# A change to a kernel

A Trainium2 kernel in raw Bass. Each change is traced through the code before it is run; then its result is given, and at the end why.

## The inputs

From the reference program:

~~~python
D_MODEL = 1024
BATCH = 1
SEQ = 256
DEPTH = 2
HEAD_DIM = 64
MOBA_HEADS = 8
DSA_HEADS = 8
MOBA_BLOCK = 256
MOBA_TOPK = 3
MOBA_QCHUNK = 32
DSA_TOPK = 256
DSA_QBLOCK = 128
IDX_HEADS = 4
IDX_DIM = 64
REL_BUCKETS = 32
REL_MAX_DIST = 1024
MLA_HEADS = 16
MLA_Q_RANK = 384
MLA_KV_RANK = 256
MLA_NOPE = 64
MLA_ROPE = 32
MLA_V = 64
MLA_QK = MLA_NOPE + MLA_ROPE
MLA_QBLOCK = 128
ROPE_BASE = 10000.0
D_FF_DENSE = 2816
N_EXPERTS = 8
TOP_K = 2
D_FF_EXPERT = 3584
EPS = 1e-6
EVEN_IN_SIZES = [MOBA_HEADS * HEAD_DIM] * 3 + [DSA_HEADS * HEAD_DIM] * 3 + [IDX_HEADS * IDX_DIM, IDX_DIM, IDX_HEADS]
D_IN_EVEN = sum(EVEN_IN_SIZES)
ODD_IN_SIZES = [MLA_Q_RANK, MLA_KV_RANK, MLA_ROPE]
D_IN_ODD = sum(ODD_IN_SIZES)
kernel_name = "hybrid_moba_dsa_mla_moe"
_drawn_inputs = setup_inputs
def setup_inputs(seed: int = 0) -> dict:
    key = jax.random.key(seed)
    ks = iter(jax.random.split(key, 40))
    f32 = jnp.float32
    def w(shape, fan_in):
        return jax.random.normal(next(ks), shape, f32) * (fan_in ** -0.5)
    def gain(shape):
        return 1.0 + 0.1 * jax.random.normal(next(ks), shape, f32)
    NE = (DEPTH + 1) // 2
    NO = DEPTH // 2
    return {
        "x": jax.random.normal(next(ks), (BATCH, SEQ, D_MODEL), f32),
        "rel_bias": 0.5 * jax.random.normal(next(ks), (REL_BUCKETS, MOBA_HEADS + DSA_HEADS), f32),
        "mix_norm_e": gain((NE, D_MODEL)),
        "w_in_e": w((NE, D_MODEL, D_IN_EVEN), D_MODEL),
        "moba_q_norm": gain((NE, HEAD_DIM)),
        "moba_k_norm": gain((NE, HEAD_DIM)),
        "dsa_q_norm": gain((NE, HEAD_DIM)),
        "dsa_k_norm": gain((NE, HEAD_DIM)),
        "w_out_e": w((NE, (MOBA_HEADS + DSA_HEADS) * HEAD_DIM, D_MODEL), (MOBA_HEADS + DSA_HEADS) * HEAD_DIM),
        "ffn_norm_e": gain((NE, D_MODEL)),
        "w_gate_e": w((NE, D_MODEL, D_FF_DENSE), D_MODEL),
        "w_up_e": w((NE, D_MODEL, D_FF_DENSE), D_MODEL),
        "w_down_e": w((NE, D_FF_DENSE, D_MODEL), D_FF_DENSE),
        "mix_norm_o": gain((NO, D_MODEL)),
        "w_in_o": w((NO, D_MODEL, D_IN_ODD), D_MODEL),
        "q_a_norm": gain((NO, MLA_Q_RANK)),
        "kv_a_norm": gain((NO, MLA_KV_RANK)),
        "w_uq": w((NO, MLA_Q_RANK, MLA_HEADS * MLA_QK), MLA_Q_RANK),
        "w_ukv": w((NO, MLA_KV_RANK, MLA_HEADS * (MLA_NOPE + MLA_V)), MLA_KV_RANK),
        "mla_q_norm": gain((NO, MLA_QK)),
        "mla_k_norm": gain((NO, MLA_QK)),
        "w_out_o": w((NO, MLA_HEADS * MLA_V, D_MODEL), MLA_HEADS * MLA_V),
        "ffn_norm_o": gain((NO, D_MODEL)),
        "w_router": w((NO, D_MODEL, N_EXPERTS), D_MODEL),
        "b_router": 0.01 * jax.random.normal(next(ks), (NO, N_EXPERTS), f32),
        "w_gate_o": w((NO, N_EXPERTS, D_MODEL, D_FF_EXPERT), D_MODEL),
        "w_up_o": w((NO, N_EXPERTS, D_MODEL, D_FF_EXPERT), D_MODEL),
        "w_down_o": w((NO, N_EXPERTS, D_FF_EXPERT, D_MODEL), D_FF_EXPERT),
    }
def setup_inputs(seed=0):
    import zlib
    import numpy as np
    out = dict(_drawn_inputs(seed))
    spreads = {}
    factors = {}
    for name, (base, spread) in spreads.items():
        noise = np.random.default_rng([zlib.crc32(name.encode()), seed]).standard_normal(out[name].shape)
        drawn = base * np.exp(spread * noise) if base else spread * noise
        out[name] = __import__('jax').numpy.asarray(drawn.astype(out[name].dtype))
    for name, factor in factors.items():
        out[name] = (out[name] * factor).astype(out[name].dtype)
    return out
~~~

## The kernel

This version passes the check below. Parts that the changes do not touch are left out, as marked.

~~~python
import concourse.bass as bass
from concourse import mybir
from contextlib import ExitStack
P = 128
S = 256
TT = S // P
D = 1024
DC = D // P
HD = 64
NH = 16
IDXH = 4
BUCKETS = 32
# ... lines 13 to 15 left out
NE = 8
FFE = 3584
# ... lines 18 to 24 left out
K_LOW = 960
K_ALL = 1024
LOG = 384
RAW = 7
STG = 6
LEAD = 3
ELEAD = 4
CW = 2048
NT = 512
G_MIX_E, G_FFN_E, G_MIX_O, G_FFN_O, G_QA, G_KVA, G_HEAD, G_MLA, G_ROWS = 0, 8, 16, 24, 32, 35, 37, 41, 43
# ... lines 35 to 37 left out
DOWN = 4 * FE_TILES
EXPERT_CHUNKS = DOWN + FFE // P // 2
PAIR_CHUNKS = 2 * EXPERT_CHUNKS
DOWN_L = 2 * DOWN
DOWN_TURNS = "LLLSLLSLLSLLSLLSLLLS" + 8 * "S"
LARGE_END = DOWN_L + DOWN_TURNS.rindex("L") + 1
PICK_AT, TURN_AT, GATHER_AT = 16, 24, DOWN_L + 8
HALF = P // 2
PAIRS = NE // 2
GROUPS = 4
GH = NH // GROUPS
def hybrid_trunk(nc, x, rel_bias, mix_norm_e, w_in_e, moba_q_norm, moba_k_norm, dsa_q_norm,
# ... lines 50 to 75 left out
    C_MOE = len(chunks)
    with ExitStack() as ctx:
        sems = {}
        def sem(name):
            if name not in sems:
                sems[name] = ctx.enter_context(nc.semaphore(name))
            return sems[name]
        def sb(name, shape, dt=f32):
            return ctx.enter_context(nc.sbuf_tensor(name, shape, dt))
        raw = sb("raw", [P, RAW, CW])
        raw_base = nc.sbuf_base - 4 * RAW * CW
        w_hi = sb("w_hi", [P, STG, CW], f32r)
        w_lo = nc.alloc_sbuf_tensor_at("w_lo", [P, RAW, CW], f32r, offset=raw_base)
        X = sb("X", [P, TT, D])
# ... lines 90 to 94 left out
        st = sb("st", [P, 96])
# ... lines 96 to 158 left out
        e_hi, z = place(z0, "e_hi", [P, FFE // P, P], f32r)
        e_lo, z = place(z, "e_lo", [P, FFE // P, P], f32r)
        es, z = place(z, "es", [P, FFE // P, P], f32r)
        sge, z = place(z, "sge", [P, 2, NT])
        he, z = place(z, "he", [P, 2, NT])
        y_hi, z = place(z, "y_hi", [P, D], f32r)
        y_lo, z = place(z, "y_lo", [P, D], f32r)
# ... lines 166 to 170 left out
        backT, z = place(z, "backT", [P, S], f32r)
        back_s, z = place(z, "back_s", [P, S], f32r)
# ... lines 173 to 175 left out
        PS = ctx.enter_context(nc.psum_tensor("PS", [P, 8, NT], f32))
        bias_dram = nc.dram_tensor("bias_scratch", [16, LOG], f32)
        raw_full = [sem(f"raw_full{i}") for i in range(RAW)]
        hi_done, lo_done, mm_done = sem("hi_done"), sem("lo_done"), sem("mm_done")
# ... lines 180 to 188 left out
        def units(k, done, late):
            return [u for u in range(FE_TILES) if done(u) + late + u % 2 == k]
# ... lines 191 to 203 left out
        def pair_chunk(k):
            if k < DOWN_L - 8:
                return k // 8 % 2 == 1, 8 * (k // 16) + k % 8
            if k < DOWN_L:
                return k >= DOWN_L - 4, DOWN - 4 + k % 4
# ... lines 209 to 214 stand in the diff
        block = ctx.enter_context(nc.Block())
        @block.sync
        def _(sp):
            for half in range(2):
                cols = slice(half * NT, (half + 1) * NT)
                sp.dma_start(X[:, :, cols], x[0].rearrange("(t p) d -> p t d", p=P)[:, :, cols])\
                    .then_inc(sem(f"x_in{half}"), 16)
            for c, src in enumerate(chunks):
                if c == 2:
                    sp.dma_start(cst[:, P:K_ALL], consts[:, P:K_ALL]).then_inc(sem("cst_in"), 16)
                    sp.dma_start(bias_in[:, 0:LOG], buckets).then_inc(sem("buckets_in"), 16)
                    sp.dma_start(bias_in[0:BUCKETS, LOG:LOG + 16], rel_bias).then_inc(sem("buckets_in"), 16)
                if c >= RAW:
                    sp.wait_ge(mm_done, c - RAW + 1)
                k, n = src.shape[1], src.shape[2]
                sp.dma_start(raw[:, c % RAW, 0:k * n].rearrange("p (k n) -> p k n", k=k), src)\
                    .then_inc(raw_full[c % RAW], 16)
            def expert_chunk(i, k, e, kl):
                slot = (C_MOE + k) % RAW
                sp.wait_ge(mm_done, C_MOE + k - RAW + 1 + i * EXPERT_CHUNKS)
# ... lines 235 to 237 left out
                elif kl < DOWN:
                    w = (w_gate_o, w_up_o)[kl // 2 % 2]
                    src = w[0][bass.ds(e, 1), (kl % 2) * 512:(kl % 2) * 512 + 512, FFE - NT:FFE]
# ... lines 241 to 244 left out
                sp.dma_start(raw[:, slot, :].rearrange("p (k n) -> p k n", k=src.shape[1]), src)\
                    .then_inc(raw_full[slot], 16)
            def expert_weights(i, e):
                for k in range(EXPERT_CHUNKS):
                    expert_chunk(i, k, e, k)
            def order_of(p):
                return sp.value_load(order[0:1, bass.ds(p, 1)], min_val=0, max_val=NE - 1)
            def pair_weights(p, k0, large_e, small_e):
                for k in range(k0, PAIR_CHUNKS):
                    small, kl = pair_chunk(k)
                    expert_chunk(2 * p, k, small_e if small else large_e, kl)
            for k in range(8):
                expert_chunk(0, k, 0, k)
            sp.wait_ge(sem("order_set"), 1)
# ... lines 259 to 265 stand in the diff
                with sp.Fori(0, NE) as e:
                    tokens = sp.value_load(need[0:1, bass.ds(e, 1)], min_val=-S, max_val=S)
                    with sp.If(tokens > 0):
                        expert_weights(e + NE, sp.value_load(order[0:1, bass.ds(e, 1)], min_val=0, max_val=NE - 1))
                    with sp.Else():
# ... lines 271 to 279 stand in the diff
            def split(c):
                assert nsplit[0] == c
                nsplit[0] += 1
                act.wait_ge(raw_full[c % RAW], 16 * (c // RAW + 1))
                if c >= STG:
                    act.wait_ge(mm_done, c - STG + 1)
                n = chunks[c].shape[1] * chunks[c].shape[2]
                nc.scalar.activation(w_hi[:, c % STG, 0:n], raw[:, c % RAW, 0:n], ACT.Copy).then_inc(hi_done, 1)
# ... lines 288 to 290 left out
            def norm_evac(q, half):
                for c in (2 * half, 2 * half + 1):
                    act.wait_ge(sem("norm_t"), 4 * q + c + 1)
                    for d in range(2):
                        dc = 2 * c + d
                        nc.scalar.activation(a_hi[:, dc, :], PS[:, 4 + c, d * S:(d + 1) * S], ACT.Copy,
                                             scale=gain[:, 8 * q + dc:8 * q + dc + 1]).then_inc(sem("norm_hi"), 1)
            def norm_squares(q, half):
# ... lines 299 to 302 left out
                cols = slice(half * NT, (half + 1) * NT)
# ... lines 304 to 311 left out
            def pair_step(s):
# ... lines 313 to 317 left out
                if 2 <= s < NH // 2 + 2:
                    for h in (2 * s - 4, 2 * s - 3):
# ... lines 320 to 322 left out
                        nc.scalar.activation(pT[:, h % 2, :], PS[:, 6, 0:LOG], ACT.Copy).then_inc(sem("at_pt"), 1)
# ... lines 324 to 370 left out
            def qk_evac(m):
                for half in range(2):
                    act.wait_ge(sem("qk_tr"), 2 * m + half + 1)
                    bank = turn_bank(m, half)
# ... lines 375 to 380 left out
                    else:
                        pair, is_k = (m - 1) // 2, (m - 1) % 2
                        dst = (qT0, kT0)[is_k][:, 4 * pair + 2 * half:4 * pair + 2 * half + 2, :]
# ... lines 384 to 386 left out
            def squares(n):
                m = IN_TURN[n]
                act.wait_ge(mm_done, C_IN + 2 * n + 2)
# ... lines 390 to 393 left out
            def root(n):
                act.wait_ge(sem("qk_ms"), IN_TURN[n])
                nc.scalar.activation(st[:, 64:80], st[:, 48:64], ACT.Sqrt).then_inc(sem("qk_rt"), 1)
# ... lines 397 to 459 left out
            for k in range(4 * FF_TILES + 4):
                split_to(max(nsplit[0], C_FF + k + 1))
                if k % 4 == 3 and k // 4 < FF_TILES:
                    j = k // 4
                    w = FF_W[j]
                    act.wait_ge(mm_done, C_FF + 4 * j + (2 if j else 3))
# ... lines 466 to 483 left out
            def lat_evac(ds):
                for d in ds:
                    bank, off = ((4, 0), (4, S), (5, 0), (6, 0), (6, S))[d]
                    act.wait_ge(sem("lat_tr"), bank - 3)
                    nc.scalar.activation(lat_hi[:, d, :], PS[:, bank, off:off + S], ACT.Copy,
                                         scale=gain[:, G_QA + d:G_QA + d + 1]).then_inc(sem("lat_hi"), 1)
            act.wait_ge(mm_done, C_LAT + 2)
            for t in range(TT):
                nc.scalar.activation(sq1[:, t * QR:(t + 1) * QR], PS[:, t, 0:QR], ACT.Square,
                                     accum_out=st[:, 24 + t:25 + t]).then_inc(sem("lat_ss"), 1)
            act.wait_ge(sem("lat_ms"), 1)
            nc.scalar.activation(st[:, 34:36], st[:, 30:32], ACT.Sqrt).then_inc(sem("lat_rt"), 1)
            split_to(C_HEADS + 2)
            lat_evac((0, 1, 2))
            act.wait_ge(mm_done, C_LAT + 4)
            act.wait_ge(sem("norm_rc"), 3)
            for t in range(TT):
                nc.scalar.activation(sq1[:, TT * QR + t * KVR:TT * QR + (t + 1) * KVR], PS[:, 2 + t, 0:KVR], ACT.Square,
                                     accum_out=st[:, 26 + t:27 + t]).then_inc(sem("lat_ss"), 1)
                nc.scalar.activation(kpj[:, t * ROPE:(t + 1) * ROPE], PS[:, 2 + t, KVR:KVR + ROPE], ACT.Square,
                                     scale=nst[:, 2, 10 + t:11 + t],
                                     accum_out=st[:, 28 + t:29 + t]).then_inc(sem("lat_ss"), 1)
            act.wait_ge(sem("lat_ms"), 2)
            nc.scalar.activation(st[:, 36:38], st[:, 32:34], ACT.Sqrt).then_inc(sem("lat_rt"), 1)
            lat_evac((3, 4))
            split_to(C_HEADS + 3)
            def group_evac(g, half):
                for h in range(GH * g + 2 * half, GH * g + 2 * half + 2):
                    act.wait_ge(sem("grp_tr"), h + 1)
                    for s, col in enumerate((G_ROWS + 4, G_MLA + 1)):
                        nc.scalar.activation(qkT[0:QKD, h, s * S:(s + 1) * S], PS[0:QKD, 6 + h % 2, s * S:(s + 1) * S],
                                             ACT.Copy, scale=gain[0:QKD, col:col + 1]).then_inc(sem("grp_ev"), 1)
            for g in range(GROUPS):
                qb, kb = 2 * (2 * g % 3), 2 * ((2 * g + 1) % 3)
                kv = PS[:, kb:kb + 2, :].rearrange("p t (h n) -> p t h n", h=GH)
                act.wait_ge(mm_done, C_HEADS + 2 * g + 1)
# ... lines 520 to 525 left out
                act.wait_ge(mm_done, C_HEADS + 2 * g + 2)
                nc.scalar.activation(sq1[:, TT * QR:TT * QR + TT * GH * 64].rearrange("p (t h n) -> p t h n", t=TT, h=GH),
                                     kv[:, :, :, 0:64], ACT.Square).then_inc(sem("grp_sq"), 1)
                nc.scalar.activation(v1[:, :, g * GH * 64:(g + 1) * GH * 64].rearrange("p t (h n) -> p t h n", h=GH),
                                     kv[:, :, :, 64:128], ACT.Copy).then_inc(sem("v_read"), 1)
                act.wait_ge(sem("grp_ms"), g + 1)
                nc.scalar.activation(st[:, 64:80], st[:, 48:64], ACT.Sqrt).then_inc(sem("grp_rt"), 1)
# ... lines 533 to 541 left out
            split_to(C_MOE)
            def esplit(i, k):
                c = C_MOE + k
                act.wait_ge(raw_full[c % RAW], 16 * (c // RAW + 1) + i * (16 * EXPERT_CHUNKS // RAW))
                act.wait_ge(mm_done, c - STG + 1 + i * EXPERT_CHUNKS)
                nc.scalar.activation(w_hi[:, c % STG, :], raw[:, c % RAW, :], ACT.Copy).then_inc(hi_done, 1)
            def turned_half(half):
                act.wait_ge(sem("norm_t"), 12 + 2 * half + 1)
                nc.scalar.activation(xT[:, 4 * half:4 * half + 2, :], PS[:, 4 + 2 * half, :].rearrange("p (d t) -> p d t", d=2),
                                     ACT.Copy).then_inc(sem("xt_act"), 1)
            def gathered(n):
                for h in range(2):
                    act.wait_ge(sem("moe_gath"), 2 * n + h + 1)
                    nc.scalar.activation(a_hi[:, 4 * h:4 * h + 4, 0:P],
                                         PS[:, 4 + h, :].rearrange("p (d t) -> p d t", d=4), ACT.Copy)\
                        .then_inc(sem("moe_xhi"), 1)
            def gathered_small(p):
# ... lines 559 to 568 stand in the diff
                    if alone:
                        act.wait_ge(sem("moe_mul"), j - 1 + n * FE_TILES)
                    else:
                        act.wait_ge(sem("sm_tr"), j - 1 + n * FE_TILES)
                nc.scalar.activation(sge[:, j % 2, :], PS[:, gate_bank(j), :], ACT.Silu).then_inc(sem("moe_silu"), 1)
            def large_high(n, j):
                act.wait_ge(sem("moe_tr"), j + 1 + n * FE_TILES)
                nc.scalar.activation(e_hi[:, 4 * j:4 * j + 4, :],
                                     PS[:, 6 + j % 2, :].rearrange("p (d t) -> p d t", d=4), ACT.Copy)\
# ... lines 578 to 584 stand in the diff
                        large_gate(2 * p, p, j, large_gates(j), False)
                    for j in units(k, large_ups, 5):
                        large_high(p, j)
                    for j in units(k, small_ups, 5):
# ... lines 589 to 592 left out
                        nc.scalar.activation(gh[:, j % 2, :, :].rearrange("p u (f t) -> p u f t", f=4),
                                             PS[:, b:b + 2, :].rearrange("p u (f h t) -> p u f h t", f=4, h=2)[:, :, :, 1, :],
                                             ACT.Copy).then_inc(sem("sm_low"), 1)
# ... lines 596 to 598 left out
                    for j in units(k, small_gates, 2):
                        act.wait_ge(mm_done, C_MOE + small_gates(j) + p * PAIR_CHUNKS)
                        act.wait_ge(sem("moe_tr"), j + 1 + p * FE_TILES)
                        nc.scalar.activation(sge[:, j % 2, :], PS[:, small_gate_bank(j), :], ACT.Copy).then_inc(sem("sm_eg"), 1)
                    for j in units(k, small_ups, 1):
                        act.wait_ge(mm_done, C_MOE + small_ups(j) + p * PAIR_CHUNKS)
                        nc.scalar.activation(he[:, j % 2, :], PS[:, small_up_bank(j), :], ACT.Copy).then_inc(sem("sm_ev"), 1)
                    for j in units(k, small_ups, 8):
                        act.wait_ge(sem("sm_mul"), j + 1 + p * FE_TILES)
                        nc.scalar.activation(es[:, 4 * j:4 * j + 4, 0:HALF],
                                             gh[:, j % 2, 1, :].rearrange("p (f t) -> p f t", f=4), ACT.Copy)\
                            .then_inc(sem("sm_hi"), 1)
# ... lines 611 to 621 stand in the diff
                    for j in units(k, gates_at, 2):
                        large_gate(i, n, j, gates_at(j), True)
                    for j in units(k, ups_at, 5):
                        large_high(n, j)
                result(i, EXPERT_CHUNKS, 0, 90)
            esplit(0, 0)
            esplit(0, 1)
            turned_half(0)
            norm_squares(3, 0)
            esplit(0, 2)
# ... lines 632 to 634 left out
            esplit(0, 3)
# ... lines 636 to 638 left out
            for p in range(PAIRS):
                pair(p, p < PAIRS - 1)
            act.wait_ge(sem("need_set"), 1)
            most = act.value_load(need[0:1, NE:NE + 1], min_val=-S, max_val=S)
            with act.If(most > 0):
                with act.Fori(0, NE) as e:
# ... lines 645 to 651 left out
                    with act.Else():
                        act.drain()
                        act.sem_inc(hi_done, EXPERT_CHUNKS)
# ... lines 655 to 657 left out
                        act.sem_inc(sem("moe_yhi"), 1)
        @block.vector
        def _(dve):
# ... lines 661 to 666 left out
            def split(c):
# ... lines 668 to 670 left out
                dve.wait_ge(hi_done, c + 1)
                if c == C_ROUTE:
                    nc.vector.tensor_tensor(wr, raw[:, c % RAW, 0:n].rearrange("p (k n) -> p k n", k=DC),
                                            gain[:, G_FFN_O:G_FFN_O + DC].unsqueeze(2).to_broadcast([P, DC, NE]),
                                            ALU.mult).then_inc(lo_done, 1)
                    return
                nc.vector.tensor_tensor(w_lo[:, c % RAW, 0:n], raw[:, c % RAW, 0:n], w_hi[:, c % STG, 0:n],
                                        ALU.subtract).then_inc(lo_done, 1)
# ... lines 679 to 690 left out
            def norm_split(q, half):
                for c in (2 * half, 2 * half + 1):
                    dve.wait_ge(sem("norm_hi"), 8 * q + 2 * c + 2)
                    for d in range(2):
                        dc = 2 * c + d
                        nc.vector.scalar_tensor_tensor(out=a_lo[:, dc, :], in0=PS[:, 4 + c, d * S:(d + 1) * S],
                                                       scalar=gain[:, 8 * q + dc:8 * q + dc + 1],
                                                       in1=a_hi[:, dc, :].bitcast(f32), op0=ALU.mult,
                                                       op1=ALU.subtract).then_inc(sem("norm_lo"), 1)
            def norm_scale(q):
# ... lines 701 to 703 left out
                nc.vector.scalar_tensor_tensor(out=nst[:, q, 6:8], in0=nst[:, q, 2:4], scalar=1.0 / D, in1=nst[:, q, 4:6],
                                               op0=ALU.mult, op1=ALU.add).then_inc(sem("norm_ms"), 1)
# ... lines 706 to 715 left out
            def pair_logits(s):
                for h in (2 * s, 2 * s + 1):
# ... lines 718 to 720 left out
                    bank = PS[:, 4 + h % 2, :]
# ... lines 722 to 743 left out
            def pair_low(p):
                dve.wait_ge(sem("at_ohi"), p + 1)
                high, low = (mix_hi, mix_lo) if p < 4 else (a_hi, a_lo)
                nc.vector.tensor_tensor(low[:, p, :], PS[:, 7, 0:S], high[:, p, :], ALU.subtract).then_inc(sem("at_olo"), 1)
            def heads(h0, n, logits, bias):
                for s in range(n + 5):
                    if s < n:
# ... lines 751 to 754 left out
                        bank = PS[:, 4 + h % 2, :]
# ... lines 756 to 954 left out
            def lat_split(ds):
                for d in ds:
                    bank, off = ((4, 0), (4, S), (5, 0), (6, 0), (6, S))[d]
# ... lines 958 to 1042 left out
            def esplit(i, k):
                c = C_MOE + k
                dve.wait_ge(hi_done, c + 1 + i * EXPERT_CHUNKS)
                nc.vector.tensor_tensor(w_lo[:, c % RAW, :], raw[:, c % RAW, :], w_hi[:, c % STG, :],
                                        ALU.subtract).then_inc(lo_done, 1)
# ... lines 1048 to 1051 left out
            def gained_half(half):
                cols = slice(half * NT, (half + 1) * NT)
# ... lines 1054 to 1058 left out
            dve.wait_ge(mm_done, C_OUTO + 2)
# ... lines 1060 to 1063 left out
            dve.wait_ge(mm_done, C_OUTO + 4)
# ... lines 1065 to 1069 left out
            dve.wait_ge(mm_done, C_ROUTE + 1)
# ... lines 1071 to 1078 left out
            low = cst[:, K_LOW:K_LOW + NE * NE].rearrange("p (e f) -> p e f", e=NE).unsqueeze(1).to_broadcast(wide)
# ... lines 1080 to 1096 left out
            def by_size():
# ... lines 1098 to 1122 left out
                nc.vector.tensor_copy(need[:, NE:NE + 1], st[0:1, 92:93]).then_inc(sem("need_set"), 1)
# ... lines 1124 to 1142 left out
            def small_picks(p):
                for t in range(TT):
                    ins = nc.vector.tensor_scalar(picks_s[:, t, :], iota[:, 0:HALF], pos[:, t, bass.ds(p + PAIRS, 1)],
                                                  nst[:, 3, 10 + t:11 + t], ALU.is_equal, ALU.mult)
                ins.then_inc(sem("sm_pick"), 1)
            def gated_picks(dst, e, c, n):
                slots = [P, P // n, n]
                for t in range(TT):
                    ins = nc.vector.tensor_scalar(dst[:, t, :].rearrange("p (a s) -> p a s", s=n),
                                                  iota[:, 0:n].unsqueeze(1).to_broadcast(slots), pos[:, t, bass.ds(e, 1)],
                                                  comb[:, t, bass.ds(c, 1)], ALU.is_equal, ALU.mult)
                ins.then_inc(sem("moe_pickg"), 1)
            def gathered(n):
                for h in range(2):
                    dve.wait_ge(sem("moe_xhi"), 2 * n + h + 1)
                    nc.vector.tensor_tensor(a_lo[:, 4 * h:4 * h + 4, 0:P], PS[:, 4 + h, :].rearrange("p (d t) -> p d t", d=4),
                                            a_hi[:, 4 * h:4 * h + 4, 0:P], ALU.subtract).then_inc(sem("moe_xlo"), 1)
            def gathered_small(p):
# ... lines 1161 to 1171 stand in the diff
                    t, h = s // 2, s % 2
                    dve.wait_ge(sem("moe_sc"), 4 * n + s + 1)
                    nc.vector.tensor_tensor(X[:, t, h * NT:(h + 1) * NT], X[:, t, h * NT:(h + 1) * NT],
                                            PS[:, BACK[s], :], ALU.add).then_inc(sem("moe_add"), 1)
            def back(i, small=False):
                dst, weight, bank = (back_s, 91, 5) if small else (backT, 90, 4)
                dve.wait_ge(sem("moe_turn"), i + 1)
                nc.vector.tensor_reduce(st[:, weight:weight + 1], PS[:, bank, 0:S], AX.X, ALU.add)
                nc.vector.tensor_scalar(dst[:, :], PS[:, bank, 0:S], 0.0, None, ALU.is_gt).then_inc(sem("moe_back"), 1)
            def large_mul(i, n, j, done, alone):
                dve.wait_ge(sem("moe_silu"), j + 1 + n * FE_TILES)
                dve.wait_ge(mm_done, C_MOE + done + i * EXPERT_CHUNKS)
# ... lines 1184 to 1189 left out
                    .then_inc(sem("moe_mul"), 1)
            def large_low(n, j):
                dve.wait_ge(sem("moe_ahi"), j + 1 + n * FE_TILES)
                nc.vector.tensor_tensor(e_lo[:, 4 * j:4 * j + 4, :], PS[:, 6 + j % 2, :].rearrange("p (d t) -> p d t", d=4),
# ... lines 1194 to 1200 stand in the diff
                        add_back(2 * p, [k - 6])
                    for j in units(k, large_ups, 2):
                        large_mul(2 * p, p, j, large_ups(j), False)
                    for j in units(k, large_ups, 7):
                        large_low(p, j)
                    for j in units(k, small_ups, 5):
# ... lines 1207 to 1209 left out
                        nc.vector.tensor_tensor(both, PS[:, b:b + 2, :].rearrange("p u (f h t) -> p u f h t", f=4, h=2)[:, :, :, 0, :],
                                                both, ALU.add).then_inc(sem("sm_sum"), 1)
# ... lines 1212 to 1215 left out
                    for j in units(k, small_ups, 9):
                        dve.wait_ge(sem("sm_hi"), j + 1 + p * FE_TILES)
                        nc.vector.tensor_tensor(es[:, 4 * j:4 * j + 4, HALF:P],
                                                gh[:, j % 2, 1, :].rearrange("p (f t) -> p f t", f=4),
                                                es[:, 4 * j:4 * j + 4, 0:HALF], ALU.subtract).then_inc(sem("sm_lo"), 1)
# ... lines 1221 to 1226 left out
                    if k == TURN_AT - 11:
                        gated_picks(pickg_s, p + PAIRS, p + PAIRS, HALF)
                    if follow and k == TURN_AT + 8:
                        picks(p + 1, P)
                    if follow and k == TURN_AT + 9:
                        small_picks(p + 1)
# ... lines 1233 to 1245 stand in the diff
                    for j in units(k, ups_at, 2):
                        large_mul(i, n, j, ups_at(j), True)
                    for j in units(k, ups_at, 7):
# ... lines 1249 to 1251 left out
                result(i, 0, 90)
                add_back(i + 1)
            picks(0, P)
            esplit(0, 1)
            gathered(0)
            dve.wait_ge(sem("count_mm"), 1)
            nc.vector.tensor_reduce(row(0), PS[:, 6, 0:TT * NE].rearrange("p (t e) -> p e t", t=TT), AX.X, ALU.add)\
# ... lines 1259 to 1262 left out
            for k in range(2, ELEAD):
                esplit(0, k)
            gates()
# ... lines 1266 to 1272 stand in the diff
                    i = e + NE
                    tokens = dve.value_load(need[0:1, bass.ds(e, 1)], min_val=-S, max_val=S)
                    with dve.If(tokens > 0):
                        picks(i, P)
                        gated_picks(pickg, i, e, P)
                        for k in range(ELEAD):
                            esplit(i, k)
                        gathered(e + PAIRS)
                        alone(i, e + PAIRS)
                    with dve.Else():
                        dve.drain()
                        dve.sem_inc(lo_done, EXPERT_CHUNKS)
                        dve.sem_inc(sem("moe_pick"), 1)
                        dve.sem_inc(sem("moe_pickg"), 1)
                        dve.sem_inc(sem("moe_xlo"), 2)
# ... lines 1288 to 1290 left out
                        dve.sem_inc(sem("moe_ylo"), 1)
                        dve.sem_inc(sem("moe_add"), 4)
        @block.gpsimd
        def _(pool):
# ... lines 1295 to 1319 left out
            nc.gpsimd.memset(y_lo[:, :].bitcast(f32), 0.0).then_inc(sem("moe_ylo"), 1)
        @block.tensor
        def _(pe):
# ... lines 1323 to 1325 left out
            def low(dst, xh, wl, last):
                return nc.tensor.matmul(dst, xh, wl, start=False, stop=last)
            def chunk(c, kn, n, body):
                pe.wait_ge(hi_done, c + 1)
                hi = w_hi[:, c % STG, 0:kn * n].rearrange("p (k n) -> p k n", k=kn)
                lo = w_lo[:, c % RAW, 0:kn * n].rearrange("p (k n) -> p k n", k=kn)
                body(hi, lo, lambda: pe.wait_ge(lo_done, c + 1)).then_inc(mm_done, 1)
            def part(c, first, last, k0, kn, n, bank, xh=a_hi, xl=a_lo, norm=None, amid=None):
                def body(hi, lo, low_ready):
                    for t in range(TT):
                        for k in range(kn):
                            kk = k0 + k
                            if norm is not None and t == 0:
                                pe.wait_ge(sem("norm_lo"), 8 * norm + kk + 1)
                            high(PS[:, bank + t, 0:n], xh[:, kk, t * P:(t + 1) * P], xl[:, kk, t * P:(t + 1) * P],
                                 hi[:, k, :], first and k == 0)
                        if t == 0:
                            low_ready()
                        for k in range(kn):
                            ins = low(PS[:, bank + t, 0:n], xh[:, k0 + k, t * P:(t + 1) * P], lo[:, k, :], last and k == kn - 1)
                        if t == 0 and amid is not None:
                            amid()
                    return ins
                chunk(c, kn, n, body)
# ... lines 1350 to 1364 left out
            def pair_mix(p):
# ... lines 1366 to 1370 left out
                dst = [PS[64 * r:64 * r + 64, 7, 0:S] for r in range(2)]
# ... lines 1372 to 1402 left out
            def heads(h0, n, q_of, k_of, v_of, probs_t):
                for s in range(n + 4):
                    if s < n:
# ... lines 1406 to 1408 left out
                        bank = PS[:, 4 + h % 2, :]
# ... lines 1410 to 1421 left out
                    if s >= 4:
# ... lines 1423 to 1426 left out
                        dst = PS[64 * (h % 2):64 * (h % 2) + 64, h // 2 % 2, 0:S]
# ... lines 1428 to 1436 left out
            def turn_heads(m):
# ... lines 1438 to 1440 left out
                for half in range(2):
                    bank = turn_bank(m, half)
# ... lines 1443 to 1543 left out
            for q in range(FFD // 256):
                pe.wait_ge(sem("ff_lo"), q + 1)
                def body(hi, lo, low_ready):
                    for half in range(2):
                        cols = slice(half * NT, (half + 1) * NT)
# ... lines 1549 to 1571 left out
            def turn_lat(ds):
                for d in ds:
                    bank, off = ((4, 0), (4, S), (5, 0), (6, 0), (6, S))[d]
# ... lines 1575 to 1630 left out
            pe.wait_ge(lo_done, C_ROUTE + 1)
            route(0)
            norm_turn(3, 1)
            route(1).then_inc(mm_done, 1)
# ... lines 1635 to 1651 left out
            def gather_small(p):
                pe.wait_ge(sem("sm_pick"), p + 1)
                for dc in range(DC):
# ... lines 1655 to 1657 left out
                ins.then_inc(sem("sm_gath"), 1)
            def turn_pick(i, small=False):
                pe.wait_ge(sem("moe_pickg"), i + 1)
                bank, gated = (5, pickg_s) if small else (4, pickg)
# ... lines 1662 to 1667 stand in the diff
                    t, half = s // 2, s % 2
                    cols = slice(half * NT, (half + 1) * NT)
                    if s == 3 and small is not None:
                        pe.wait_ge(sem("sm_xlo"), small)
                    nc.tensor.matmul(PS[:, BACK[s], :], slots[:, t * P:(t + 1) * P], y_hi[:, cols], start=True, stop=False)
                    nc.tensor.matmul(PS[:, BACK[s], :], slots[:, t * P:(t + 1) * P], y_lo[:, cols], start=False, stop=True)\
                        .then_inc(sem("moe_sc"), 1)
            def echunk(i, k, kn, body):
                c = C_MOE + k
                hi = w_hi[:, c % STG, :].rearrange("p (k n) -> p k n", k=kn)
                lo = w_lo[:, c % RAW, :].rearrange("p (k n) -> p k n", k=kn)
                pe.wait_ge(hi_done, c + 1 + i * EXPERT_CHUNKS)
                body(hi, False)
                pe.wait_ge(lo_done, c + 1 + i * EXPERT_CHUNKS)
                body(lo, True).then_inc(mm_done, 1)
            def products(dst, xh, xl, w, low, first, last):
                if low:
                    return nc.tensor.matmul(dst, xh, w, start=False, stop=last)
                ins = nc.tensor.matmul(dst, xh, w, start=first, stop=False)
                return ins if xl is None else nc.tensor.matmul(dst, xl, w, start=False, stop=False)
# ... lines 1688 to 1724 left out
            def pair_waits(p, small, kl):
                units0 = p * FE_TILES
                if kl < DOWN - 4 and kl % 4 == 0:
# ... lines 1728 to 1732 left out
                    elif T >= 1:
                        pe.wait_ge(sem("sm_ev" if up else "sm_eg"), 2 * T + units0)
                    elif not up:
                        pe.wait_ge(sem("moe_xlo"), 2 * p + 1)
                elif kl == 2 and not small:
                    pe.wait_ge(sem("moe_xlo"), 2 * p + 2)
                elif kl == DOWN - 4:
                    if small:
# ... lines 1741 to 1743 left out
                elif kl == DOWN:
                    if small:
                        pe.wait_ge(sem("sm_ev"), FE_TILES + units0)
                    else:
                        pe.wait_ge(sem("sm_sum"), FE_TILES - 1 + units0)
                if kl >= DOWN and (kl - DOWN) % 2 == 0:
                    pe.wait_ge(sem("sm_lo" if small else "moe_alo"), (kl - DOWN) // 2 + 1 + units0)
            def pair(p, follow):
# ... lines 1752 to 1758 stand in the diff
                    if k == 1:
                        if p:
                            pe.wait_ge(sem("moe_add"), 8 * p)
                        gather_small(p)
                    if k == 3:
                        bring_back(2 * p, small=p + 1, slots=back_s if p else backT)
# ... lines 1765 to 1768 left out
                    for j in units(k, large_ups, 2):
# ... lines 1770 to 1772 left out
                        else:
                            pe.wait_ge(sem("moe_add"), 8 * p + j + 1)
                        turn_large(j)
                    for j in units(k, small_ups, 2):
# ... lines 1777 to 1779 left out
                        if j == 1:
                            pe.wait_ge(sem("moe_add"), 8 * p + 4)
                        if j == 3:
                            pe.wait_ge(sem("moe_back"), 2 * p + 2)
                        if j == 5:
                            pe.wait_ge(sem("sm_eg"), 6 + p * FE_TILES)
                        turn_small(j)
# ... lines 1787 to 1797 stand in the diff
                    if k < DOWN - 4 and k >= 8 and k % 4 == 0:
                        pe.wait_ge(sem("moe_mul" if k // 4 % 2 else "moe_silu"), 2 * (k // 8) + n * FE_TILES)
                    if k == DOWN - 4:
                        pe.wait_ge(sem("moe_back"), i + 1)
# ... lines 1802 to 1805 left out
                    echunk(i, k, 4 if DOWN - 4 <= k < DOWN else 2, lambda w, low: large_body(k, w, low, 0))
                    if k == PICK_AT:
                        turn_pick(i)
                    for j in units(k, ups_at, 2):
                        pe.wait_ge(sem("moe_mul"), j + 1 + n * FE_TILES)
                        if j >= 2:
# ... lines 1812 to 1825 stand in the diff
                    i = e + NE
                    tokens = pe.value_load(need[0:1, bass.ds(e, 1)], min_val=-S, max_val=S)
                    with pe.If(tokens > 0):
                        gather(e + PAIRS)
                        alone(i, e + PAIRS)
                    with pe.Else():
                        pe.drain()
                        pe.sem_inc(mm_done, EXPERT_CHUNKS)
# ... lines 1834 to 1836 left out
                        pe.sem_inc(sem("moe_sc"), 4)
# ... lines 1838 to 1852 left out
    half = ROPE // 2
# ... lines 1854 to 1884 left out
~~~

## The check

Each version is built for the chip and then run in the instruction-level simulator with its race detector on. The run must end, and the outputs must be finite and agree with the reference within bounds. A version can fail by a data race, a semaphore race, a deadlock, NaN or inf, wrong values, a read of memory that it has not written, or a refusal by the build. The simulator fills memory that was never written with NaN and refuses most reads of bytes that still belong to an earlier tile.

## Change 1, to the kernel above

~~~diff
--- before.py
+++ after.py
@@ -209,6 +209,9 @@
             kind = DOWN_TURNS[k - DOWN_L]
             return kind == "S", DOWN + DOWN_TURNS[:k - DOWN_L].count(kind)
         BACK = (6, 7, 4, 5)
+        LAST_BACK = (0, 2, 1, 3)
+        yl_hi = e_hi[:, 0:DC, :].rearrange("p k t -> p (k t)")
+        yl_lo = e_lo[:, 0:DC, :].rearrange("p k t -> p (k t)")
         def turn_bank(m, half):
             return (4, 6, 4, 0, 2)[m] + half
         N_GAINS = 6 + 4
@@ -259,7 +262,6 @@
             pair_weights(0, 8, 0, order_of(PAIRS))
             for p in range(1, PAIRS):
                 pair_weights(p, 0, order_of(p), order_of(p + PAIRS))
-            sp.wait_ge(sem("moe_add"), 4 * (NE + 1))
             sp.wait_ge(sem("need_set"), 1)
             most = sp.value_load(need[0:1, NE:NE + 1], min_val=-S, max_val=S)
             with sp.If(most > 0):
@@ -271,9 +273,13 @@
                         sp.wait_ge(mm_done, C_MOE + (e + NE) * EXPERT_CHUNKS)
                         for slot in range(RAW):
                             sp.sem_inc(raw_full[slot], 16 * EXPERT_CHUNKS // RAW)
-                sp.wait_ge(sem("moe_add"), 4 * (2 * NE + 1))
-            sp.dma_start(out[0].rearrange("(t p) d -> p t d", p=P), X[:, :, :]).then_inc(sem("stored"), 16)
-            sp.wait_ge(sem("stored"), 16)
+                sp.wait_ge(sem("moe_add"), 8 * NE)
+            for n, s in enumerate(LAST_BACK):
+                t, half = s // 2, s % 2
+                sp.wait_ge(sem("moe_add"), 4 * (NE - 1) + n + 1)
+                sp.dma_start(out[0][t * P:(t + 1) * P, half * NT:(half + 1) * NT], X[:, t, half * NT:(half + 1) * NT])\
+                    .then_inc(sem("stored"), 16)
+            sp.wait_ge(sem("stored"), 4 * 16)
         @block.scalar
         def _(act):
             nsplit = [0]
@@ -559,10 +565,28 @@
                 act.wait_ge(sem("sm_gath"), p + 1)
                 nc.scalar.activation(a_hi[:, :, P:P + HALF], PS[:, 5, :].rearrange("p (d t) -> p d t", d=DC), ACT.Copy)\
                     .then_inc(sem("sm_xhi"), 1)
-            def result(i, done, bank, weight):
+            def result(i, done, bank, weight, dst=y_hi):
                 act.wait_ge(mm_done, C_MOE + done + i * EXPERT_CHUNKS)
-                nc.scalar.activation(y_hi[:, :].rearrange("p (a n) -> p a n", a=2), PS[:, bank:bank + 2, :], ACT.Copy,
+                nc.scalar.activation(dst[:, :].rearrange("p (a n) -> p a n", a=2), PS[:, bank:bank + 2, :], ACT.Copy,
                                      scale=st[:, weight:weight + 1]).then_inc(sem("moe_yhi"), 1)
+            def last_esplit(k):
+                c = C_MOE + k
+                i = 2 * (PAIRS - 1)
+                act.wait_ge(raw_full[c % RAW], 16 * (c // RAW + 1) + i * (16 * EXPERT_CHUNKS // RAW))
+                act.wait_ge(mm_done, c - STG + 1 + i * EXPERT_CHUNKS)
+                for half in range(2):
+                    cols = slice(half * NT, (half + 1) * NT)
+                    nc.scalar.activation(w_hi[:, c % STG, :].rearrange("p (k n) -> p k n", k=2)[:, :, cols],
+                                         raw[:, c % RAW, :].rearrange("p (k n) -> p k n", k=2)[:, :, cols], ACT.Copy)\
+                        .then_inc(hi_done if half else sem("end_hi"), 1)
+            def last_result():
+                for half in range(2):
+                    if half:
+                        act.wait_ge(mm_done, C_MOE + PAIRS * PAIR_CHUNKS)
+                    else:
+                        act.wait_ge(sem("end_mm"), 1)
+                    nc.scalar.activation(y_hi[:, half * NT:(half + 1) * NT], PS[:, half, :], ACT.Copy, scale=st[:, 91:92])\
+                        .then_inc(sem("moe_yhi") if half else sem("end_yhi"), 1)
             def large_gate(i, n, j, done, alone):
                 act.wait_ge(mm_done, C_MOE + done + i * EXPERT_CHUNKS)
                 if j >= 2:
@@ -578,7 +602,10 @@
                     .then_inc(sem("moe_ahi"), 1)
             def pair(p, follow):
                 for k in range(ELEAD, PAIR_CHUNKS + ELEAD * follow):
-                    esplit(2 * p, k)
+                    if follow or k < PAIR_CHUNKS - 1:
+                        esplit(2 * p, k)
+                    else:
+                        last_esplit(k)
                     if k == ELEAD:
                         gathered_small(p)
                     for j in units(k, large_gates, 2):
@@ -611,11 +638,11 @@
                     if follow and k == GATHER_AT + 4:
                         gathered(p + 1)
                     if k == LARGE_END + 3:
-                        result(2 * p, LARGE_END, 2, 90)
+                        result(2 * p, LARGE_END, 2, 90, y_hi if follow else yl_hi)
                     if follow and k == PAIR_CHUNKS + ELEAD - 1:
                         result(2 * p, PAIR_CHUNKS, 0, 91)
                 if not follow:
-                    result(2 * p, PAIR_CHUNKS, 0, 91)
+                    last_result()
             def alone(i, n):
                 for k in range(ELEAD, EXPERT_CHUNKS):
                     esplit(i, k)
@@ -1161,11 +1188,37 @@
                 dve.wait_ge(sem("sm_xhi"), p + 1)
                 nc.vector.tensor_tensor(a_hi[:, :, P + HALF:2 * P], PS[:, 5, :].rearrange("p (d t) -> p d t", d=DC),
                                         a_hi[:, :, P:P + HALF], ALU.subtract).then_inc(sem("sm_xlo"), 1)
-            def result(i, bank, weight):
+            def last_esplit(k):
+                c = C_MOE + k
+                i = 2 * (PAIRS - 1)
+                for half in range(2):
+                    if half:
+                        dve.wait_ge(hi_done, c + 1 + i * EXPERT_CHUNKS)
+                    else:
+                        dve.wait_ge(sem("end_hi"), 1)
+                    cols = slice(half * NT, (half + 1) * NT)
+                    part = lambda w: w.rearrange("p (k n) -> p k n", k=2)[:, :, cols]
+                    nc.vector.tensor_tensor(part(w_lo[:, c % RAW, :]), part(raw[:, c % RAW, :]), part(w_hi[:, c % STG, :]),
+                                            ALU.subtract).then_inc(lo_done if half else sem("end_lo"), 1)
+            def last_result(half):
+                if half:
+                    dve.wait_ge(sem("moe_yhi"), NE)
+                else:
+                    dve.wait_ge(sem("end_yhi"), 1)
+                cols = slice(half * NT, (half + 1) * NT)
+                nc.vector.scalar_tensor_tensor(out=y_lo[:, cols], in0=PS[:, half, :], scalar=st[:, 91:92],
+                                               in1=y_hi[:, cols].bitcast(f32), op0=ALU.mult, op1=ALU.subtract)\
+                    .then_inc(sem("moe_ylo") if half else sem("end_ylo"), 1)
+            def last_add(n):
+                s = LAST_BACK[n]
+                t, cols = s // 2, slice(s % 2 * NT, (s % 2 + 1) * NT)
+                dve.wait_ge(sem("moe_sc"), 4 * NE + n + 1)
+                nc.vector.tensor_tensor(X[:, t, cols], X[:, t, cols], PS[:, BACK[s], :], ALU.add).then_inc(sem("moe_add"), 1)
+            def result(i, bank, weight, hi=y_hi, lo=y_lo):
                 dve.wait_ge(sem("moe_yhi"), i + 1)
-                nc.vector.scalar_tensor_tensor(out=y_lo[:, :].rearrange("p (a n) -> p a n", a=2), in0=PS[:, bank:bank + 2, :],
+                nc.vector.scalar_tensor_tensor(out=lo[:, :].rearrange("p (a n) -> p a n", a=2), in0=PS[:, bank:bank + 2, :],
                                                scalar=st[:, weight:weight + 1],
-                                               in1=y_hi[:, :].bitcast(f32).rearrange("p (a n) -> p a n", a=2),
+                                               in1=hi[:, :].bitcast(f32).rearrange("p (a n) -> p a n", a=2),
                                                op0=ALU.mult, op1=ALU.subtract).then_inc(sem("moe_ylo"), 1)
             def add_back(n, parts=range(4)):
                 for s in parts:
@@ -1194,7 +1247,10 @@
                                         e_hi[:, 4 * j:4 * j + 4, :], ALU.subtract).then_inc(sem("moe_alo"), 1)
             def pair(p, follow):
                 for k in range(ELEAD, PAIR_CHUNKS + ELEAD * follow):
-                    esplit(2 * p, k)
+                    if follow or k < PAIR_CHUNKS - 1:
+                        esplit(2 * p, k)
+                    else:
+                        last_esplit(k)
                     if k == ELEAD:
                         gathered_small(p)
                     if 6 <= k < 10:
@@ -1233,13 +1289,19 @@
                     if follow and k == GATHER_AT + 5:
                         gathered(p + 1)
                     if k == LARGE_END + 3:
-                        result(2 * p, 2, 90)
-                    if LARGE_END + 5 <= k < LARGE_END + 9:
+                        if follow:
+                            result(2 * p, 2, 90)
+                        else:
+                            result(2 * p, 2, 90, yl_hi, yl_lo)
+                    if follow and LARGE_END + 5 <= k < LARGE_END + 9:
                         add_back(2 * p + 1, [k - LARGE_END - 5])
                     if follow and k == PAIR_CHUNKS + ELEAD - 1:
                         result(2 * p + 1, 0, 91)
                 if not follow:
-                    result(2 * p + 1, 0, 91)
+                    last_result(0)
+                    last_result(1)
+                    for n in range(4):
+                        last_add(n)
             def alone(i, n):
                 for k in range(ELEAD, EXPERT_CHUNKS):
                     esplit(i, k)
@@ -1266,7 +1328,6 @@
             combine()
             for p in range(PAIRS):
                 pair(p, p < PAIRS - 1)
-            add_back(NE)
             most = dve.value_load(need[0:1, NE:NE + 1], min_val=-S, max_val=S)
             with dve.If(most > 0):
                 with dve.Fori(0, NE) as e:
@@ -1662,6 +1723,38 @@
                 for t in range(TT):
                     ins = nc.tensor.transpose(PS[:, bank, t * P:(t + 1) * P], gated[:, t, :], ident)
                 ins.then_inc(sem("moe_turn"), 1)
+            def last_back(small):
+                if not small:
+                    pe.wait_ge(sem("moe_ylo"), NE)
+                slots, hi, lo = (back_s, y_hi, y_lo) if small else (backT, yl_hi, yl_lo)
+                for n, s in enumerate(LAST_BACK):
+                    t, half = s // 2, s % 2
+                    cols = slice(half * NT, (half + 1) * NT)
+                    if small and n == 0:
+                        pe.wait_ge(sem("end_ylo"), 1)
+                    if small and n == 2:
+                        pe.wait_ge(sem("moe_ylo"), NE + 1)
+                    nc.tensor.matmul(PS[:, BACK[s], :], slots[:, t * P:(t + 1) * P], hi[:, cols], start=not small, stop=False)
+                    nc.tensor.matmul(PS[:, BACK[s], :], slots[:, t * P:(t + 1) * P], lo[:, cols], start=False, stop=small)\
+                        .then_inc(sem("moe_sc"), 1)
+            def last_chunk():
+                k = PAIR_CHUNKS - 1
+                i = 2 * (PAIRS - 1)
+                c = C_MOE + k
+                f0 = FFE // P - 2
+                hi = w_hi[:, c % STG, :].rearrange("p (k n) -> p k n", k=2)
+                lo = w_lo[:, c % RAW, :].rearrange("p (k n) -> p k n", k=2)
+                for w, low, early, late in ((hi, False, sem("end_hi"), hi_done), (lo, True, sem("end_lo"), lo_done)):
+                    for half in range(2):
+                        if half:
+                            pe.wait_ge(late, c + 1 + i * EXPERT_CHUNKS)
+                        else:
+                            pe.wait_ge(early, 1)
+                        for kk in range(2):
+                            ins = products(PS[:, half, :], es[:, f0 + kk, :], None, w[:, kk, half * NT:(half + 1) * NT],
+                                           low, False, kk == 1)
+                        if low:
+                            ins.then_inc(mm_done if half else sem("end_mm"), 1)
             def bring_back(n, small=None, slots=backT):
                 pe.wait_ge(sem("moe_ylo"), n + 1)
                 for s in range(4):
@@ -1752,7 +1845,9 @@
                 for k in range(PAIR_CHUNKS):
                     small, kl = pair_chunk(k)
                     pair_waits(p, small, kl)
-                    if small:
+                    if not follow and k == PAIR_CHUNKS - 1:
+                        last_chunk()
+                    elif small:
                         echunk(2 * p, k, 4 if DOWN - 4 <= kl < DOWN else 2, lambda w, low: small_body(kl, w, low))
                     else:
                         echunk(2 * p, k, 4 if DOWN - 4 <= kl < DOWN else 2, lambda w, low: large_body(kl, w, low, 2))
@@ -1787,11 +1882,13 @@
                     if follow and k == GATHER_AT:
                         pe.wait_ge(sem("sm_sum"), FE_TILES + p * FE_TILES)
                         gather(p + 1)
-                    if k == LARGE_END + 2:
+                    if follow and k == LARGE_END + 2:
                         pe.wait_ge(sem("sm_sum"), FE_TILES + p * FE_TILES)
-                        if follow:
-                            pe.wait_ge(sem("moe_xlo"), 2 * p + 4)
+                        pe.wait_ge(sem("moe_xlo"), 2 * p + 4)
                         bring_back(2 * p + 1)
+                if not follow:
+                    last_back(False)
+                    last_back(True)
             def alone(i, n):
                 pe.wait_ge(sem("moe_xlo"), 2 * n + 2)
                 for k in range(EXPERT_CHUNKS):
@@ -1812,14 +1909,12 @@
                             pe.wait_ge(sem("moe_alo"), j - 1 + n * FE_TILES)
                         turn_large(j)
                 bring_back(i + 1)
-                pe.wait_ge(sem("moe_add"), 4 * i + 8)
+                pe.wait_ge(sem("moe_add"), 4 * i + 4)
             gather(0)
             pe.wait_ge(sem("count_set"), 1)
             for p in range(PAIRS):
                 pair(p, p < PAIRS - 1)
             pe.wait_ge(sem("moe_add"), 4 * NE)
-            bring_back(NE, slots=back_s)
-            pe.wait_ge(sem("moe_add"), 4 * NE + 4)
             most = pe.value_load(need[0:1, NE:NE + 1], min_val=-S, max_val=S)
             with pe.If(most > 0):
                 with pe.Fori(0, NE) as e:
~~~

### Trace

1. The hunks in order.
 - Top: `LAST_BACK`, and `yl_hi`/`yl_lo` as views of `e_hi`/`e_lo`, blocks 0..7.
 - SP: the `moe_add` waits change, and the store becomes four quarter DMAs on `stored`.
 - ACT: `result` gets `dst`. `last_esplit` (`end_hi`, `hi_done`) and `last_result` (`end_mm`, `end_yhi`, `moe_yhi`) are new, and `pair` uses them.
 - DVE: `last_esplit` (`end_lo`), `last_result` (`end_ylo`) and `last_add` are new. `result` gets `hi`/`lo`. The last pair skips `add_back(7)`, and `add_back(NE)` goes.
 - PE: `last_back` (banks 6,4,7,5) and `last_chunk` (banks 0,1) are new. The last pair skips `bring_back(7)` and its `sm_sum` wait. `bring_back(NE)` goes, and the `alone` wait becomes `4*i+4`.

2. Constants. FE_TILES is 7, so DOWN = 28, EXPERT_CHUNKS = 42, PAIR_CHUNKS = 84 and DOWN_L = 56. The first 20 letters of DOWN_TURNS hold 14 L, the last at index 18, so LARGE_END = 75. Chunk 83 is "S" with kl = 28+13 = 41. The last pair is p = 3, i = 6.

3. The view. `e_hi[:, 0:DC, :]` has 8*128 = 1024 contiguous elements, the shape of `y_hi`, in f32r. ACT writes it at k = 78 after `mm_done` reaches C_MOE+75+6*42, meaning that chunks 0..74 of the pair are finished, all large down chunks among them. Does anything still read e_hi? The new last chunk reads `es`. DVE's `large_low` read e_hi before `moe_alo`, which PE awaited before the large down chunks. DVE writes yl_lo only after `moe_yhi` 7, and e_lo's readers were the same finished large chunks. Closed.

4. `moe_yhi` and `moe_ylo`. Pairs 0..2 give 6 yhi increments. The large result of pair 3 gives 7, and half 1 of `last_result` gives 8. DVE waits for i+1 = 7 and then NE = 8. ylo starts at 1 from the Pool memset and goes to 7 after three pairs, 8 with yl_lo and 9 with the last half. PE waits for 8 (large) and 9 (small, n == 2). Small n = 0,1 use half 0 (s = 0,2) and wait for `end_ylo`; n = 2,3 use half 1. All match.

5. `moe_sc` and `moe_add`. `bring_back(0..6)` gives 28. `last_back(False)` takes it to 32 and `last_back(True)` to 36. DVE waits `4*NE+n+1` = 33..36, which only the small pass can supply, since PE alone increments in the main path and its matmuls complete in order. moe_add is 28 after `add_back(6)`, then 29..32. SP waits 29..32, and addition n is quarter LAST_BACK[n] on both sides. The four stores share `stored`, but the only wait is for the full 64, so the Trainium skill's DMA page warning about partial counts does not bite.

6. Fallback loop, e = 0, i = 8. `bring_back(9)` waits ylo 10, and the base 9 plus one result gives it. DVE `result(8)` waits yhi 9: 8+1. `add_back(9)` waits moe_sc 37..40 from base 36. moe_add goes from 32 to 36 = 4*i+4. At e = 7 it is 64 = 8*NE, SP's wait. The Else branch adds 4 and 4. Some lines of `alone` are left out, so a stale moe_add wait there cannot be excluded; the printed ones agree.

7. `last_esplit`. w_lo lies at `raw_base`, on top of raw, slot for slot. Does DVE's half-0 write into w_lo destroy raw that ACT still reads for half 1? With k = 2 and n = 1024, half 0 covers elements 0..511 and 1024..1535; half 1 covers 512..1023 and 1536..2047. The bytes are disjoint, but the ranges interleave. Would the detector treat spans as overlapping? The passing code loads `X[:, :, cols]` in two DMAs with no wait between them, interleaved in the same way, and passes, so interleaving alone is not reported. DVE half 0 waits `end_hi`, half 1 waits `hi_done` c+1. ACT keeps the esplit waits for the slot. Closed.

8. `last_chunk`. The sequence is hi half 0 (bank 0) after end_hi, hi half 1 (bank 1) after hi_done, lo half 0 after end_lo with `end_mm` on its second matmul, then lo half 1 with mm_done. `first` is False, so each adds to the existing sum; stop comes only at kk = 1 of the low pass. f0 = 28-2 = 26, and kl = 41 is the 14th small down chunk, blocks 26 and 27. `es` for these was awaited at kl = 40 through `sm_lo` 7+units0. mm_done is incremented once, as before.

9. Bank conflicts at the end. ACT reads bank 0 after `end_mm` while PE writes bank 1. DVE reads bank 0 after end_yhi while ACT reads bank 1 after mm_done. DVE takes bank 1 after moe_yhi 8. No bank has two engines at once. y_hi was last read by PE in `bring_back(6)`. end_mm sits on a later matmul, and the Trainium skill's TensorE page says that matmuls end in program order. y_lo is covered through end_yhi.

10. `last_back(False)` writes banks 6,4,7,5 with the `sm_sum` wait gone. Can DVE or ACT still be reading small turns there? PE waited `sm_lo` for j = 6 before chunk kl = 40. DVE does sm_lo at lateness 9, after sm_sum at lateness 5, and sm_lo waits ACT's sm_hi, which follows ACT's sm_low. Hence those reads have ended. Large turns in 6/7 ended by moe_alo 7. `add_back(6)` reads ended by the moe_add wait for 8*3+4 = 28 in the small turns, and the pick turns in 4/5 by the moe_back wait for 8. Closed by the es wait.

11. Accumulation. The large hi matmul has start=True, which clears its bank; large lo and both small matmuls have start=False. The four sums sit in four different banks, so no start clears another, and nothing writes between the passes. DVE reads bank 6 after 33 while PE writes bank 4, then 7, then 5: different banks. The last small lo matmul has stop=True. backT goes with weight 90 and back_s with 91, as in the older calls.

12. Stalls. ACT at k = 78 needs chunk 74 finished, whose split came four turns earlier. PE waits for moe_ylo 8 after chunk 83, and DVE produces it at its own k = 78. After chunk 83, end_mm → end_yhi → end_ylo → small half 0 → moe_sc → moe_add has no back edge. SP's need_set does not depend on it.

13. X. DVE adds to quarters s = 2,1,3 while SP stores quarter 0: disjoint bytes. Store shapes are [128, 512] on both sides, and DMA takes partitions from dim 0. If the fallback runs, SP first waits for 64, so no quarter is stored early.

14. Weighing. No fault is found. The riskiest new access is the half-wise overwrite of raw by w_lo while ACT reads the other half, closed by the disjoint `cols` and the `end_hi` wait. Next is the reuse of banks 4..7 without `sm_sum`, closed by the `sm_lo` wait at kl = 40. What remains is the unseen part of `alone`. The forecast is a pass.

Verdict before the run: it passes the check (chance of passing: 89 in 100).

### Result

The version passed the check. It also gave the right result on a Trainium2 chip.

## Why change 1 passed

A near version failed with a data race:

~~~text
RaceCondition: Single-core race (core 0)
READ(y_hi_95) without proper synchronization with prior op WRITE(y_hi_95) which is Activation instruction #904, but this READ is only synchronized with Activation instructions through #903.
Prior Instruction I-4284 : ACT Activation wait:S[mm_done]>=406 out=[dt.float32r@y_hi_95_set+512:[[1024, 128], [1, 512]]] in=[dt.float32@PS_set+512:[[4096, 128], [1, 512]], 0, dt.float32@st_set+91:[[96, 128], [1, 1]], 0] func=ActivationFunctionType.Copy  update:S[moe_yhi]++1
[cut]
~~~

From that version to this one:

~~~diff
--- before.py
+++ after.py
@@ -1726,5 +1726,5 @@
             def last_back(small):
                 if not small:
-                    pe.wait_ge(sem("moe_ylo"), NE - 1)
+                    pe.wait_ge(sem("moe_ylo"), NE)
                 slots, hi, lo = (back_s, y_hi, y_lo) if small else (backT, yl_hi, yl_lo)
                 for n, s in enumerate(LAST_BACK):
@@ -1734,5 +1734,5 @@
                         pe.wait_ge(sem("end_ylo"), 1)
                     if small and n == 2:
-                        pe.wait_ge(sem("moe_ylo"), NE)
+                        pe.wait_ge(sem("moe_ylo"), NE + 1)
                     nc.tensor.matmul(PS[:, BACK[s], :], slots[:, t * P:(t + 1) * P], hi[:, cols], start=not small, stop=False)
                     nc.tensor.matmul(PS[:, BACK[s], :], slots[:, t * P:(t + 1) * P], lo[:, cols], start=False, stop=small)\
~~~

The easiest place to break is the offset of one in `moe_ylo`. Pool's memset of `y_lo` increments it once before any result exists. Pairs 0 to 2 add six, making 7. The last pair's large result, written to `yl_lo`, makes 8, and `last_result(1)` makes 9. Half 1 of `y_hi` and `y_lo` is therefore ready only at 9, which `pe.wait_ge(sem("moe_ylo"), NE + 1)` asks for before the small pass reads `cols` 512 to 1023. That wait also covers ACT's write, because DVE waits for `moe_yhi` at `NE` before its own half 1.

The near version waited there for `NE`, a value the large result had already supplied. Its message names the write: ACT #904, `y_hi_95_set+512`, updating `moe_yhi`, while the read is synchronized only through #903. That is half 1 of `last_result`. The message prints no reader; likely it is PE's small matmul at n == 2.

The near version's other wait, `NE - 1` for the large pass, was also one short. However, PE had already waited for `end_lo`, which DVE issues after the large result, so that order likely held anyway (not run alone). The rule that a read must be synchronized with its producer's write comes from the message; the counts come from the code.

The trace in hindsight. The forecast was right. Step 4 decided it: it starts `moe_ylo` at 1 from the memset and reaches 8 and 9, exactly the two thresholds in which the near version differs. Steps 3, 5 to 9 and 11 to 13 recount correctly. Step 10 has one false number: "ended by moe_alo 7". At p = 3 the wait is `(kl - DOWN) // 2 + 1 + units0` = 7 + 21 = 28; its conclusion stands. The result settles two doubts: step 7's interleaved halves of `w_lo` over `raw` are not reported as a race, and neither is the removal of the `sm_sum` wait in step 10. Step 6 rested partly on left-out lines of `alone`; whether the run entered that fallback is not printed.

To carry over. When a last round is split into halves and extra results share a counting semaphore, recount from its first increment, a memset's included, and check that each wait's value cannot be reached before the half it guards is written.
